# Rework of the gate scratch layout, the second input norm's statistics, and the final fold of the far-token sums

A Trainium2 kernel in raw Bass, reviewed for correctness before it was run.

## The reference

~~~python
import jax, jax.numpy as jnp
from jax import lax
import numpy as np
D_MODEL = 2048
BATCH = 1
SEQ = 512
DEPTH = 1
CHUNK = 64
D_MIX = D_MODEL
SB_HEADS = 8
SB_HEAD_DIM = 128
SB_WIDTH = SB_HEADS * SB_HEAD_DIM
SB_BLOCK = 128
SG_GROUPS = 8
SG_WIDTH = D_MIX - SB_WIDTH
SG_GROUP_DIM = SG_WIDTH // SG_GROUPS
SG_BLOCK = 128
IN_WIDTH = 3 * SB_WIDTH + 2 * SG_WIDTH
PEER_HEADS = 8
PEER_N_KEYS = 128
PEER_N_EXPERTS = PEER_N_KEYS * PEER_N_KEYS
PEER_KEY_DIM = 128
PEER_TOPK = 16
PEER_TOKEN_BLOCK = 128
RMS_EPS = 1e-6
kernel_name = 'hybrid_stickbreak_gmlp_peer'
def rms_norm(x, gain=None):
    xf = x.astype(jnp.float32)
    y = xf * lax.rsqrt(jnp.mean(xf * xf, axis=-1, keepdims=True) + RMS_EPS)
    if gain is not None:
        y = y * gain.astype(jnp.float32)
    return y.astype(x.dtype)
def stick_breaking_attention(q, k, v):
    b, s, h, d = q.shape
    scale = d ** -0.5
    outs = []
    for i in range(s // SB_BLOCK):
        start, end = i * SB_BLOCK, (i + 1) * SB_BLOCK
        z = jnp.einsum('bqhd,bkhd->bhqk', q[:, start:end], k[:, :end]).astype(jnp.float32) * scale
        t_pos = start + jnp.arange(SB_BLOCK)[:, None]
        s_pos = jnp.arange(end)[None, :]
        strict = s_pos < t_pos
        log_rem = jnp.where(strict, jax.nn.log_sigmoid(-z), 0.0)
        tail = lax.cumsum(log_rem, axis=3, reverse=True) - log_rem
        w = jnp.where(strict, jnp.exp(jax.nn.log_sigmoid(z) + tail), 0.0)
        outs.append(jnp.einsum('bhqk,bkhd->bqhd', w.astype(v.dtype), v[:, :end]))
    return jnp.concatenate(outs, axis=1)
def chunked_spatial_gating(u, v, w_s, b_s, g_v):
    b, s, g, c = u.shape
    n = s // SG_BLOCK
    chunk_id = jnp.arange(SG_BLOCK) // CHUNK
    mask = chunk_id[:, None] >= chunk_id[None, :]
    w = jnp.where(mask[None], w_s, 0.0).astype(v.dtype)
    vb = rms_norm(v, g_v).reshape(b, n, SG_BLOCK, g, c)
    mixed = jnp.einsum('gpq,bnqgc->bnpgc', w, vb) + b_s.T[None, None, :, :, None].astype(v.dtype)
    return u * mixed.reshape(b, s, g, c)
def peer_ffn(h, w_query, sub_keys, expert_u, expert_v):
    b, s, d = h.shape
    t = b * s
    hf = h.reshape(t, d)
    q = rms_norm((hf @ w_query).reshape(t, PEER_HEADS, 2 * PEER_KEY_DIM))
    q = q.reshape(t, PEER_HEADS, 2, PEER_KEY_DIM)
    s1 = jnp.einsum('thk,nk->thn', q[:, :, 0], sub_keys[0]).astype(jnp.float32)
    s2 = jnp.einsum('thk,nk->thn', q[:, :, 1], sub_keys[1]).astype(jnp.float32)
    v1, i1 = lax.top_k(s1, PEER_TOPK)
    v2, i2 = lax.top_k(s2, PEER_TOPK)
    n_cand = PEER_TOPK * PEER_TOPK
    cand_score = (v1[..., :, None] + v2[..., None, :]).reshape(t, PEER_HEADS, n_cand)
    cand_idx = (i1[..., :, None] * PEER_N_KEYS + i2[..., None, :]).reshape(t, PEER_HEADS, n_cand)
    top_score, top_pos = lax.top_k(cand_score, PEER_TOPK)
    expert_idx = jnp.take_along_axis(cand_idx, top_pos, axis=-1)
    gate = jax.nn.softmax(top_score, axis=-1)
    nb = t // PEER_TOKEN_BLOCK
    k_tot = PEER_HEADS * PEER_TOPK
    def block(args):
        hb, idx, gb = args
        u_sel = jnp.take(expert_u, idx, axis=0)
        act = jax.nn.gelu(jnp.einsum('tkd,td->tk', u_sel, hb).astype(jnp.float32), approximate=False) * gb
        v_sel = jnp.take(expert_v, idx, axis=0)
        return jnp.einsum('tk,tkd->td', act.astype(hb.dtype), v_sel)
    out = lax.map(block, (hf.reshape(nb, PEER_TOKEN_BLOCK, d),
                          expert_idx.reshape(nb, PEER_TOKEN_BLOCK, k_tot),
                          gate.reshape(nb, PEER_TOKEN_BLOCK, k_tot)))
    return out.reshape(b, s, d)
def setup_inputs(seed: int = 0) -> dict:
    key = jax.random.key(seed)
    ks = jax.random.split(key, 16)
    f32 = jnp.float32
    nrm = lambda k, shape, scale: jax.random.normal(k, shape, f32) * scale
    gain = lambda k, shape: 1.0 + 0.02 * jax.random.normal(k, shape, f32)
    return {
        'x': jax.random.normal(ks[0], (BATCH, SEQ, D_MODEL), f32),
        'norm_mix': gain(ks[1], (DEPTH, D_MODEL)),
        'w_in': nrm(ks[2], (DEPTH, D_MODEL, IN_WIDTH), D_MODEL ** -0.5),
        'q_norm': gain(ks[3], (DEPTH, SB_HEAD_DIM)),
        'k_norm': gain(ks[4], (DEPTH, SB_HEAD_DIM)),
        'sg_norm': gain(ks[5], (DEPTH, SG_GROUPS, SG_GROUP_DIM)),
        'sg_w': nrm(ks[6], (DEPTH, SG_GROUPS, SG_BLOCK, SG_BLOCK), SG_BLOCK ** -0.5),
        'sg_b': 1.0 + 0.1 * jax.random.normal(ks[7], (DEPTH, SG_GROUPS, SG_BLOCK), f32),
        'out_norm_sb': gain(ks[8], (DEPTH, SB_WIDTH)),
        'out_norm_sg': gain(ks[9], (DEPTH, SG_WIDTH)),
        'w_out': nrm(ks[10], (DEPTH, D_MIX, D_MODEL), D_MIX ** -0.5),
        'norm_ffn': gain(ks[11], (DEPTH, D_MODEL)),
        'peer_w_query': nrm(ks[12], (DEPTH, D_MODEL, PEER_HEADS * 2 * PEER_KEY_DIM), D_MODEL ** -0.5),
        'peer_sub_keys': nrm(ks[13], (DEPTH, 2, PEER_N_KEYS, PEER_KEY_DIM), PEER_KEY_DIM ** -0.5),
        'peer_u': nrm(ks[14], (DEPTH, PEER_N_EXPERTS, D_MODEL), D_MODEL ** -0.5),
        'peer_v': nrm(ks[15], (DEPTH, PEER_N_EXPERTS, D_MODEL), PEER_HEADS ** -0.5),
    }
def reference(x, norm_mix, w_in, q_norm, k_norm, sg_norm, sg_w, sg_b, out_norm_sb, out_norm_sg,
              w_out, norm_ffn, peer_w_query, peer_sub_keys, peer_u, peer_v):
    b, s, _ = x.shape
    for layer in range(DEPTH):
        h = rms_norm(x, norm_mix[layer])
        proj = h @ w_in[layer]
        q, k, v, u_g, v_g = jnp.split(
            proj, [SB_WIDTH, 2 * SB_WIDTH, 3 * SB_WIDTH, 3 * SB_WIDTH + SG_WIDTH], axis=-1)
        q = rms_norm(q.reshape(b, s, SB_HEADS, SB_HEAD_DIM), q_norm[layer])
        k = rms_norm(k.reshape(b, s, SB_HEADS, SB_HEAD_DIM), k_norm[layer])
        v = v.reshape(b, s, SB_HEADS, SB_HEAD_DIM)
        y_sb = stick_breaking_attention(q, k, v).reshape(b, s, SB_WIDTH)
        u_g = jax.nn.gelu(u_g, approximate=False).reshape(b, s, SG_GROUPS, SG_GROUP_DIM)
        v_g = jax.nn.gelu(v_g, approximate=False).reshape(b, s, SG_GROUPS, SG_GROUP_DIM)
        y_sg = chunked_spatial_gating(u_g, v_g, sg_w[layer], sg_b[layer], sg_norm[layer]).reshape(b, s, SG_WIDTH)
        y = jnp.concatenate([rms_norm(y_sb, out_norm_sb[layer]), rms_norm(y_sg, out_norm_sg[layer])], axis=-1)
        x = x + y @ w_out[layer]
        h2 = rms_norm(x, norm_ffn[layer])
        x = x + peer_ffn(h2, peer_w_query[layer], peer_sub_keys[layer], peer_u[layer], peer_v[layer])
    return x
_drawn_inputs = setup_inputs
def setup_inputs(seed=0):
    import zlib
    import numpy as np
    out = dict(_drawn_inputs(seed))
    spreads = {}
    factors = {'q_norm': 5.451,
     'k_norm': 5.368,
     'sg_norm': 4.2,
     'out_norm_sb': 3.449,
     'out_norm_sg': 3.451,
     'norm_ffn': 3.034}
    for name, (base, spread) in spreads.items():
        noise = np.random.default_rng([zlib.crc32(name.encode()), seed]).standard_normal(out[name].shape)
        drawn = base * np.exp(spread * noise) if base else spread * noise
        out[name] = __import__('jax').numpy.asarray(drawn.astype(out[name].dtype))
    for name, factor in factors.items():
        out[name] = (out[name] * factor).astype(out[name].dtype)
    return out
~~~

## The kernel before

This version passed the check below.

Parts that the change does not touch are left out, as marked.

~~~python
from contextlib import ExitStack
import concourse.bass as bass
from concourse import mybir
ALU = mybir.AluOpType
ACT = mybir.ActivationFunctionType
AX_X = mybir.AxisListType.X
F32 = mybir.dt.float32
F32R = mybir.dt.float32r
U32 = mybir.dt.uint32
P = 128
SEQ = 512
D = 2048
KD = D // P
HEADS = 8
HD = 128
WIDTH = HEADS * HD
NBANK = 8
BANK = 512
EPS = 1e-6
BIG = 1.0e30
PH = 8
NK = 128
TOPK = 16
NEG = -3.0e38
PIECE = 2048
KQ = 4
GROUP = 4
N_GROUPS = NK // GROUP
SCALE = float(HD) ** -0.5
NB = SEQ - P
TB = NB // P
G2 = 64
NEAR = NB - G2
HALVES = P // G2
GSTEP = 64
BATCHES = NEAR // GSTEP
G_PARTS = 4
PRE = 72
PRE_GROUPS = PRE // GROUP
IN_ORDER = (0, 1, 2, 3, 4, 5, 8, 9, 6, 7)
Q_PART, K_PART, V_PART, G_PART, U_PART = range(5)
IN_A, IN_B0, OUT_A, IN_B1, QUERY_A, IN_B2, OUT_B, QUERY_B, AHEAD = 0, 40, 44, 60, 62, 78, 112, 128, 144
DOWN = AHEAD + PRE
BOTH = DOWN + GROUP * (PRE_GROUPS - 1)
LAST = BOTH + 2 * GROUP * (N_GROUPS - PRE_GROUPS)
N_PIECES = LAST + GROUP
V_BOTH = GROUP * (PRE_GROUPS - 1)
# ... lines 48 to 53 left out
SLOT = [n % 4 if n < IN_B2 else (n - IN_B2) % 3 if n < AHEAD else (n - AHEAD) % 4 for n in range(N_PIECES)]
USE = [SLOT[:n + 1].count(SLOT[n]) for n in range(N_PIECES)]
USE0 = [SLOT[:AHEAD].count(s) for s in range(4)]
WIDE_END = 36
PLACE = [5 + n % 6 - 4 if n < WIDE_END and n % 6 >= 4 else n % 6 if n < WIDE_END else 4 if SLOT[n] == 3 and n >= AHEAD
         else SLOT[n] for n in range(N_PIECES)]
PREV_AT = [max([m for m in range(max(0, n - 200), n) if PLACE[m] == PLACE[n]], default=-1) for n in range(N_PIECES)]
POOL_A = range(IN_B2, 92)
# ... lines 62 to 71 left out
ROWS = [("u", s) for s in range(P)] + [("v", s) for s in range(P)] + [("out", 0), ("h", 0)] + \
       [("u2", s) for s in range(G2)] + [("v2", s) for s in range(G2)]
N_ROWS = len(ROWS)
ROWS_AT = [0] * N_PIECES
ATTEND_ROWS = (2, 2, 2, 2, 2, 2, 2, 0)
AHEAD_TILE = 12
HOT_FIRST = 3 * AHEAD_TILE + 1
RETRIEVE_ROWS = (4, 8, 12, 16, 20)
N_HOT = NEAR // 4
HOT_RING = 3
HOT_BATCH = (4, 4, 4, 4, 0, 0)
HOT_ROWS = (1, 0, 1, 0, 2, 2)
HOT_AT = [0] * PRE
for _i in range(len(HOT_BATCH) * BATCHES):
    HOT_AT[HOT_FIRST + _i] = HOT_BATCH[_i % len(HOT_BATCH)]
HOT_END = HOT_FIRST + len(HOT_BATCH) * BATCHES
BATCH_END = [HOT_FIRST + len(HOT_BATCH) * _b + 3 for _b in range(BATCHES)]
# ... lines 89 to 108 left out
ROW_POS = [n for n in range(N_PIECES) for _ in range(ROWS_AT[n])]
# ... lines 110 to 118 left out
ROW_BUF, ROW_PREV = row_buffers()
ROW_FULL = [sum(32 if ROWS[q][0] == "h" else 16 for q in range(r + 1) if ROW_BUF[q] == ROW_BUF[r])
            for r in range(N_ROWS)]
ROW_LAG = 3
def gather_lag(n):
    return 2 if n >= DOWN else ROW_LAG
U_BATCH = 32
(IN_NORM_A, IN_NORM_B, MIX_NORM_A, FFN_NORM_A, MIX_NORM_B, FFN_NORM_B) = range(6)
def layer(nc, x, nm, nf, ny, qn, kn, sgn, sgw, sgb, keys, w_in, w_out, w_q, pu, u_rows, pv, v_rows, nf_row, out):
    gates = nc.dram_tensor("gates_scratch", (NK // 2, NK, BATCHES, 2, GSTEP), F32).ap()
    spill = nc.dram_tensor("gelu_scratch", (PRE, P, NEAR), F32).ap()
    x1_d = nc.dram_tensor("x1_scratch", (SEQ, D), F32).ap()
    h2_d = nc.dram_tensor("h2_scratch", (G2, D), F32).ap()
    def at(name, shape, dt, kb):
        return nc.alloc_sbuf_tensor_at(name, shape, dt, offset=16512 + int(kb * 1024))
    places = (0, 16, 32, 164, 96, 60, 76)
    ring_hi = [at(f"ring_hi_{s}", [P, PIECE], F32R, kb) for s, kb in enumerate(places)]
    ring_raw = [at(f"ring_raw_{s}", [P, PIECE], F32, kb + 8) for s, kb in enumerate(places)]
    ring_lo = [at(f"ring_lo_{s}", [P, PIECE], F32R, kb + 8) for s, kb in enumerate(places)]
    def place(n):
        return PLACE[n]
    bT_hi = at("bT_hi", [P, KD, NB], F32R, 48)
    bT_lo = at("bT_lo", [P, KD, NB], F32R, 72)
    aT_hi = at("aT_hi", [P, KD, P], F32R, 132)
    aT_lo = at("aT_lo", [P, KD, P], F32R, 140)
    junk_in = at("junk_in", [P, D], F32, 48)
    qTA = at("qTA", [P, HEADS, P], F32, 48)
    sptA = at("sptA", [P, HEADS, P], F32, 52)
    spA = at("spA", [P, HEADS, P], F32, 56)
    x0B = at("x0B", [P, TB, D], F32, 96)
    gA = at("gA", [P, WIDTH], F32, 120)
    sgwA = at("sgwA", [P, HEADS, P], F32, 124)
    sgnA = at("sgnA", [P, WIDTH], F32, 128)
    xA = at("xA", [P, D], F32, 148)
    kT0 = at("kT0", [P, HEADS, P], F32, 156)
    vA = at("vA", [P, WIDTH], F32, 160)
# ... lines 155 to 241 left out
    statB = part(72).rearrange("p (s t h) -> p s t h", s=3, t=TB)
    def ss_of(stage, n):
        return ss[:, 8 * stage:8 * stage + n]
    with ExitStack() as ctx:
        ps = ctx.enter_context(nc.psum_tensor("ps", [P, NBANK, BANK], F32))
        def sem(name):
            return ctx.enter_context(nc.semaphore(name))
# ... lines 249 to 287 left out
        g_loaded = [sem(f"gates_loaded_{q}") for q in range(2)]
        gin_loaded = [sem(f"gelu_loaded_{b}") for b in range(2)]
        act_made, ahi_made, alo_made = sem("act_made"), sem("a_hi_made"), sem("a_lo_made")
        d_made, y_added = sem("down_done"), sem("expert_y_added")
        gathered = [sem(f"gathered_{b}") for b in range(5)]
        row_used, far_gelu, far_weight = sem("row_used"), sem("far_gelu"), sem("far_weight")
        in_psum = sem("gelu_in_psum")
        s_out0, acc_copied, fold_made, folded, fin, s_stored = (sem("out_a_stored"), sem("acc_copied"), sem("fold_made"),
                                                               sem("folded"), sem("out_added"), sem("out_stored"))
        s_xend, fin_turned = sem("x_end_loaded"), sem("fin_turned")
        block = ctx.enter_context(nc.Block())
        def wait_piece(eng, n):
            eng.wait_ge(freed[SLOT[n]], USE[n])
        def gate_part(b, g):
            n = NK // 2 // G_PARTS
            return (gates.rearrange("h j b i t -> j h b (i t)")[:, g * n:(g + 1) * n, b, :],
                    gbuf[:].rearrange("p (h i) t -> p h (i t)", i=2)[:, g * n:(g + 1) * n, :])
        def z_of(n):
            first = 1 + 3 * (n % 2)
            return ps[:, first:first + 3, :].rearrange("p b n -> p (b n)")
        def y_bank(n):
            return 7 * (n % 2)
        def turn_bank(n, j):
            return 7 * ((n + 1 + j) % 2)
        def mix_bank(h):
            return 7 * ((h // 2 + 1 + h) % 2)
        def bcast(ap, shape, *axes):
            for a in axes:
                ap = ap.unsqueeze(a)
            return ap.broadcast_to(shape)
        acc = ps[:, 4:8, :].rearrange("p b n -> p (b n)")
        TURN_BANKS = {IN_NORM_A: (2, 3, 4, 5), MIX_NORM_A: (5, 6, 7, 0), FFN_NORM_A: (2, 3, 4, 0),
                      IN_NORM_B: (2, 3, 4, 5), MIX_NORM_B: (0, 1, 2, 3), FFN_NORM_B: (0, 1, 2, 3)}
        GAIN_OF = {IN_NORM_A: 0, IN_NORM_B: 0, MIX_NORM_A: 1, MIX_NORM_B: 1, FFN_NORM_A: 2, FFN_NORM_B: 2}
        SQ_A = {0: 4, 1: 8, 2: 12, 3: 16, 6: 20, 7: 24}
        SQ_B = {0: 36, 1: 48, 2: 60, 3: 72, 6: 84, 7: 96}
        SP_A, SP_B = {Q_PART: 0, K_PART: 1, G_PART: 2}, {Q_PART: 0, K_PART: 1, G_PART: 2}
        ZB = {0: ((0, 0, TB * P),), 1: ((512, 0, TB * P),), 2: ((896, P, P), (1024, 2 * P, P)),
# ... lines 326 to 335 left out
        def _(sp_eng):
            cursor = [0]
            def load_upto(last):
                while cursor[0] <= min(last, N_PIECES - 1):
                    n = cursor[0]
# ... lines 341 to 366 left out
                        src = pv[n - DOWN]
                    elif n < LAST:
                        m = (n - BOTH) // 2
                        src = pv[V_BOTH + m] if (n - BOTH) % 2 else pu[PRE + m]
                    else:
                        src = pv[NK - GROUP + n - LAST]
                    sp_eng.dma_start(ring_raw[place(n)][:], src).then_inc(full[SLOT[n]], 16)
            by_tile = x.rearrange("(t p) d -> p t d", p=P)
            sp_eng.dma_start(xA[:], x[0:P, :]).then_inc(s_xa, 16)
            load_upto(3)
            sp_eng.dma_start(sgwA[:], sgw).then_inc(s_sgp, 16)
            sp_eng.dma_start(sgnA[:], sgn).then_inc(s_sgp, 16)
            load_upto(7)
            sp_eng.dma_start(x0B[:], by_tile[:, 1:4, :]).then_inc(s_xb, 16)
            load_upto(62)
            sp_eng.wait_ge(o_a, 4)
            sp_eng.dma_start(x1_d[0:P, :], xA[:]).then_inc(x1_stored, 16)
            load_upto(79)
            sp_eng.wait_ge(freed[3], USE[75])
            sp_eng.dma_start(nfA[:], nf_row).then_inc(s_nf, 16)
            load_upto(OUT_B + 2)
            sp_eng.dma_start(sgwB[:], sgw).then_inc(s_sgp, 16)
            sp_eng.dma_start(sgnB[:], sgn).then_inc(s_sgp, 16)
            sp_eng.wait_ge(pv_done, HEADS)
            sp_eng.wait_ge(qk_normed, 2 * HEADS)
            sp_eng.dma_start(x1B[:], by_tile[:, 1:4, :]).then_inc(s_x1b, 16)
            load_upto(OUT_B + 5)
            sp_eng.wait_ge(mixed, HEADS)
# ... lines 395 to 399 left out
            sp_eng.wait_ge(h3_made, 1)
            sp_eng.dma_start(h2_d, x1B[P - G2:P, TB - 1, :]).then_inc(h3_stored, 16)
            load_upto(AHEAD + 2)
            sp_eng.wait_ge(x1_stored, 32)
            sp_eng.wait_ge(turned[FFN_NORM_B], KD)
            sp_eng.wait_ge(sb_done, 4)
            for b in range(BATCHES):
                load_upto(AHEAD + BATCH_END[b] + 4)
                sp_eng.wait_ge(g_out, 16 * (b + 1))
                for g in range(G_PARTS // 2):
                    sp_eng.dma_start(*gate_part(b, g)).then_inc(g_stored, 16)
            load_upto(DOWN - 2)
            def load_gates(q):
                if q >= 2:
                    sp_eng.wait_ge(act_made, 2 * q - 2)
                sp_eng.dma_start(g_pair[q % 2][:], gates[q].rearrange("j b i t -> j (b i t)"))\
                      .then_inc(g_loaded[q % 2], 16)
            def load_gelu(i):
                sp_eng.wait_ge(ahead_stored[i % 2], 16 * (i // 2 + 1))
                if i >= 2:
                    sp_eng.wait_ge(in_psum, i - 1)
                sp_eng.dma_start(g_in[i % 2][:], spill[i]).then_inc(gin_loaded[i % 2], 16)
            sp_eng.wait_ge(g_stored, 16 * G_PARTS * BATCHES)
            for i in range(2):
                load_gates(i)
# ... lines 425 to 439 left out
                if m % 2 == 0 and PRE + m + 2 < NK:
                    load_gates((PRE + m) // 2 + 1)
                load_upto(BOTH + 2 * m + 5)
            wait_piece(sp_eng, LAST - 2)
            for t in range(3):
                sp_eng.dma_start(x_end[t][:], x1_d[(t + 1) * P:(t + 2) * P, :]).then_inc(s_xend, 16)
            sp_eng.dma_start(x_end[3][0:G2, :], x1_d[SEQ - G2:SEQ, :]).then_inc(s_xend, 16)
            for c in range(GROUP):
                cols = slice(c * BANK, (c + 1) * BANK)
                for t in range(3):
                    n = P if t < 2 else NEAR - 2 * P
                    sp_eng.wait_ge(fin, 3 * c + t + 1)
                    sp_eng.dma_start(out[(t + 1) * P:(t + 1) * P + n, cols], x_end[t][0:n, cols])\
                          .then_inc(s_stored, 16)
            sp_eng.wait_ge(fin, 3 * GROUP + 1)
            sp_eng.dma_start(out[SEQ - G2:SEQ, :], x_end[3][0:G2, :]).then_inc(s_stored, 16)
            sp_eng.wait_ge(s_stored, 16 * (3 * GROUP + 1))
            sp_eng.wait_ge(s_out0, 16)
        @block.gpsimd
        def _(pool):
            made = [0]
            def const(ins):
                made[0] += 1
                ins.then_inc(s_const, 1)
                pool.wait_ge(s_const, made[0])
# ... lines 465 to 495 left out
            def gather(r):
# ... lines 497 to 523 left out
                else:
                    pool.wait_ge(h3_stored, 16)
                    for h in range(HALVES):
                        pool.dma_start(dst[h * G2:(h + 1) * G2, :], h2_d).then_inc(gathered[b], 16)
            pool.wait_ge(far_sel, 2)
            pool.wait_ge(h_far_made, 1)
# ... lines 530 to 545 left out
        def _(act):
            cursor = [0]
            def hi_upto(last):
                while cursor[0] <= last:
# ... lines 550 to 552 left out
                    act.activation(ring_hi[place(n)][:], ring_raw[place(n)][:], ACT.Copy).then_inc(hi_ok[SLOT[n]], 1)
            def root(stage, n):
                act.wait_ge(var_made, stage + 1)
                act.activation(ss_of(stage, n), ss_of(stage, n), ACT.Sqrt).then_inc(rooted, 1)
            def turn_hi_a(stage):
                for k in range(KD):
                    act.wait_ge(turned[stage], k // 4 * 4 + 4)
                    act.activation(aT_hi[:, k, :], ps[:, TURN_BANKS[stage][k // 4], (k % 4) * P:(k % 4 + 1) * P],
                                   ACT.Copy, scale=gains[:, GAIN_OF[stage], k:k + 1]).then_inc(t_hi[stage], 1)
            def turn_hi_b(stage, first, end):
                for k in range(first, end):
                    act.wait_ge(turned[stage], k + 1)
                    act.activation(bT_hi[:, k, :], ps[:, TURN_BANKS[stage][k % 4], 0:NB], ACT.Copy,
                                   scale=gains[:, GAIN_OF[stage], k:k + 1]).then_inc(t_hi[stage], 1)
            squares = [0]
            def square_head(src, dst, n):
# ... lines 569 to 571 left out
                act.activation(sq[:].rearrange("p a n -> p (a n)")[:, j * HD:(j + 1) * HD], src, ACT.Square,
                               accum_out=dst).then_inc(sq_made, 1)
                squares[0] += 1
            out_a = {Q_PART: qA, K_PART: kA, V_PART: vA, G_PART: gA, U_PART: uA}
# ... lines 576 to 612 left out
            act.wait_ge(s_xa, 16)
            act.activation(junk_in[:], xA[:], ACT.Square, accum_out=ss_of(IN_NORM_A, 1)).then_inc(row_sq[IN_NORM_A], 1)
            root(IN_NORM_A, 1)
            hi_upto(1)
            act.wait_ge(s_par, 16 * 7)
            turn_hi_a(IN_NORM_A)
            for i in range(10):
                if i < 9:
                    hi_upto(4 * i + 5)
                    evac_a(i)
                if i == 1:
                    act.wait_ge(s_xb, 16)
                    act.wait_ge(row_sq[IN_NORM_A], 1)
                    for t in range(TB):
                        act.activation(junk_in[:], x0B[:, t, :], ACT.Square, accum_out=ss_of(IN_NORM_B, 3)[:, t:t + 1])\
                           .then_inc(row_sq[IN_NORM_B], 1)
                        act.wait_ge(row_sq[IN_NORM_B], t + 1)
                    root(IN_NORM_B, TB)
                elif i == 3:
                    act.wait_ge(st_var, 1)
                    act.activation(statA[:, 0:2, :], statA[:, 0:2, :], ACT.Sqrt).then_inc(st_root, 1)
                elif i == 5:
                    act.wait_ge(qkT_a, 8)
                    act.activation(qTA[:], ps[:, 4:6, :].rearrange("p b (h n) -> p (b h) n", h=4), ACT.Copy, scale=qgain)\
                       .then_inc(qkT_a_out, 1)
                    act.wait_ge(qkT_a, 16)
                    act.activation(kT0[:], ps[:, 6:8, :].rearrange("p b (h n) -> p (b h) n", h=4), ACT.Copy, scale=kgain)\
                       .then_inc(qkT_a_out, 1)
                elif i == 6:
                    zA = ps[:, 2:4, :].rearrange("p b (h n) -> p (b h) n", h=4)
                    act.wait_ge(z_a, 1)
                    act.activation(sptA[:], zA, ACT.Abs).then_inc(z_a_ln, 1)
                    act.wait_ge(z_a_ln, 1)
                    act.activation(sptA[:], sptA[:], ACT.Exp, scale=-1.0).then_inc(z_a_ln, 1)
                    act.wait_ge(z_a_ln, 2)
                    act.activation(sptA[:], sptA[:], ACT.Ln, bias=1.0).then_inc(z_a_ln, 1)
                elif i == 7:
                    act.wait_ge(st_var, 2)
# ... lines 651 to 653 left out
                elif i == 8:
# ... lines 655 to 657 left out
                    act.activation(junkA[:], qA[:], ACT.Square, accum_out=ss_of(MIX_NORM_A, 2)[:, 0:1])\
                       .then_inc(row_sq[MIX_NORM_A], 1)
                    turn_hi_b(IN_NORM_B, 0, 8)
                    hi_upto(39)
# ... lines 662 to 665 left out
            act.wait_ge(gated_a, HEADS)
            act.wait_ge(row_sq[MIX_NORM_A], 1)
            act.activation(junkA[:], uA[:], ACT.Square, accum_out=ss_of(MIX_NORM_A, 2)[:, 1:2])\
               .then_inc(row_sq[MIX_NORM_A], 1)
            root(MIX_NORM_A, 2)
            hi_upto(45)
            turn_hi_a(MIX_NORM_A)
            evac_b(0)
            for c in range(4):
                hi_upto(OUT_A + 4 * c + 5)
                act.wait_ge(o_a, c + 1)
                act.wait_ge(row_sq[MIX_NORM_A], 2)
                if c >= 2:
                    act.wait_ge(row_sq[FFN_NORM_A], c - 1)
                act.activation(junkA[:, (c % 2) * BANK:(c % 2 + 1) * BANK], xA[:, c * BANK:(c + 1) * BANK], ACT.Square,
                               accum_out=ss_part[:, c:c + 1]).then_inc(row_sq[FFN_NORM_A], 1)
            root(FFN_NORM_A, 1)
            hi_upto(63)
            turn_hi_a(FFN_NORM_A)
            SA_BANK = (4, 0, 4, 0)
# ... lines 686 to 695 left out
            for c in range(4):
# ... lines 697 to 703 left out
                if c == 0:
                    act.wait_ge(row_sq[FFN_NORM_A], 4)
                else:
                    act.wait_ge(qa_turned, c)
                act.activation(qrA[:, c % 2, :], ps[:, 1 + c % 2, :], ACT.Copy).then_inc(qa_out, 1)
                for h in range(2):
                    if c >= 2:
                        act.wait_ge(qa_sq, 2 * c + h - 3)
                    act.activation(junkQ[:, 2 * (c % 2) + h, :], ps[:, 1 + c % 2, 256 * h:256 * h + 256], ACT.Square,
                                   accum_out=rqA[:, 2 * c + h:2 * c + h + 1]).then_inc(qa_sq, 1)
            hi_upto(80)
            copy_q_turned(3)
# ... lines 716 to 733 left out
            def square_y(half, t, n):
                act.wait_ge(row_sq[MIX_NORM_B], n)
                act.activation(junkB[:], projB[(Q_PART, U_PART)[half]][:, t, :], ACT.Square,
                               accum_out=ss_of(MIX_NORM_B, 6)[:, half * TB + t:half * TB + t + 1])\
                   .then_inc(row_sq[MIX_NORM_B], 1)
            def softplus_parts(n):
                z = z_of(n)[:, 0:1152]
                act.wait_ge(z_done, n + 1)
                act.activation(sp_t[:, n % 2, :], z, ACT.Abs).then_inc(z_step, 1)
                act.wait_ge(z_step, 2 * n + 1)
                act.activation(sp_t[:, n % 2, :], sp_t[:, n % 2, :], ACT.Exp, scale=-1.0).then_inc(z_step, 1)
                act.wait_ge(z_step, 2 * n + 2)
                act.activation(sp_t[:, n % 2, :], sp_t[:, n % 2, :], ACT.Ln, bias=1.0).then_inc(z_ln, 1)
# ... lines 747 to 787 left out
            FAR_GELUS = []
# ... lines 789 to 861 left out
            def a_hi_of(i, src):
                g, c = i // GROUP, i % GROUP
                act.wait_ge(act_made, i + 1)
                if i == 0:
                    act.wait_ge(g_stored, 16 * G_PARTS * BATCHES)
                act.activation(a_hi[:, g % 2, c, :], src, ACT.Copy).then_inc(ahi_made, 1)
            jj = 0
# ... lines 869 to 890 left out
            for i in range(GROUP, PRE):
                v = i - GROUP
                n = DOWN + v
                act.wait_ge(y_added, 4 * v + 1)
                act.wait_ge(alo_made, GROUP)
                gelu_to_psum(i, i % 4)
# ... lines 897 to 912 left out
            wait_piece(act, LAST - 2)
            act.activation(acc_out[:], acc, ACT.Copy).then_inc(acc_copied, 1)
        @block.vector
        def _(dve):
            cursor = [0]
            def lo_upto(last):
                while cursor[0] <= last:
                    n = cursor[0]
# ... lines 921 to 925 left out
                    dve.tensor_tensor(ring_lo[s][:], ring_raw[s][:], ring_hi[s][:].bitcast(F32), ALU.subtract)\
                       .then_inc(lo_ok[SLOT[n]], 1)
            def inverse_rms(stage, n, width, n_sq, diagonals=True):
                dve.wait_ge(row_sq[stage], n_sq)
                s = ss_of(stage, n)
                dve.tensor_scalar(s, s, 1.0 / width, EPS, ALU.mult, ALU.add).then_inc(var_made, 1)
                dve.wait_ge(rooted, stage + 1)
                dve.reciprocal(s, s).then_inc(inverted, 1)
                dve.wait_ge(inverted, stage + 1)
            def diagonals(stage, n):
                for j in range(n):
                    dve.tensor_scalar(diag[:, j, :], ident[:], ss_of(stage, n)[:, j:j + 1], None, ALU.mult)\
# ... lines 938 to 952 left out
            def invert_stats(st, n_sq):
                dve.wait_ge(sq_made, n_sq)
                dve.tensor_scalar(st, st, 1.0 / HD, EPS, ALU.mult, ALU.add).then_inc(st_var, 1)
                stats[0] += 1
                dve.wait_ge(st_root, stats[0])
                dve.reciprocal(st, st).then_inc(st_inv, 1)
                dve.wait_ge(st_inv, stats[0])
            dve.wait_ge(s_const, 10)
            inverse_rms(IN_NORM_A, 1, D, 1)
            diagonals(IN_NORM_A, 1)
            lo_upto(1)
            dve.wait_ge(s_par, 16 * 7)
            turn_lo_a(IN_NORM_A)
            dve.wait_ge(s_sgp, 32)
            dve.memset(sgwA[64:128, :, 0:64], 0.0).then_inc(s_sgm, 1)
            dve.tensor_scalar(qgain, qgain, SCALE, None, ALU.mult).then_inc(s_sgm, 1)
            lo_upto(9)
            inverse_rms(IN_NORM_B, TB, D, TB)
            dve.wait_ge(turned[IN_NORM_A], KD)
            diagonals(IN_NORM_B, TB)
            lo_upto(17)
            invert_stats(statA[:, 0:2, :], SQ_A[3])
            for j, src in ((0, qA), (1, kA)):
                heads = src[:].rearrange("p (h c) -> p h c", h=HEADS)
                dve.tensor_tensor(heads, heads, bcast(statA[:, j, :], [P, HEADS, HD], 2), ALU.mult).then_inc(qk_a, 1)
            zA = ps[:, 2:4, :].rearrange("p b (h n) -> p (b h) n", h=4)
            lo_upto(29)
            dve.wait_ge(z_a_ln, 3)
            dve.scalar_tensor_tensor(out=spA[:], in0=zA, scalar=0.0, in1=sptA[:], op0=ALU.max, op1=ALU.add)\
               .then_inc(sp_a, 1)
            dve.wait_ge(sp_a, 1)
            dve.tensor_tensor(spA[:], spA[:], bcast(keep[:], [P, HEADS, P], 1), ALU.mult).then_inc(sp_a, 1)
            lo_upto(33)
            dve.wait_ge(tails_a, 1)
            dve.tensor_tensor(zA, zA, bcast(block_m[:], [P, HEADS, P], 1), ALU.add).then_inc(zb_a, 1)
            invert_stats(statA[:, 2, :], SQ_A[7])
            for h in range(HEADS):
                cols = slice(h * HD, (h + 1) * HD)
                dve.scalar_tensor_tensor(out=gA[:, cols], in0=gA[:, cols], scalar=statA[:, 2, h:h + 1],
                                         in1=sgnA[:, cols], op0=ALU.mult, op1=ALU.mult).then_inc(vb_a, 1)
            lo_upto(37)
            turn_lo_b(IN_NORM_B, 0, 8)
            lo_upto(39)
            turn_lo_b(IN_NORM_B, 8, KD)
            lo_upto(43)
            dve.wait_ge(in_out_a, 10)
# ... lines 999 to 1004 left out
            inverse_rms(MIX_NORM_A, 2, WIDTH, 2)
            dve.wait_ge(turned[IN_NORM_B], KD)
            diagonals(MIX_NORM_A, 2)
            lo_upto(45)
            turn_lo_a(MIX_NORM_A)
            for c in range(4):
                lo_upto(OUT_A + 4 * c + 5)
                wait_piece(dve, OUT_A + 4 * c + 3)
                col = xA[:, c * BANK:(c + 1) * BANK]
                dve.tensor_tensor(col, ps[:, (c + 1) % 2, :], col, ALU.add).then_inc(o_a, 1)
            dve.wait_ge(row_sq[FFN_NORM_A], 4)
            dve.tensor_reduce(ss_of(FFN_NORM_A, 1), ss_part[:, 0:4], AX_X, ALU.add).then_inc(row_sq[FFN_NORM_A], 1)
            inverse_rms(FFN_NORM_A, 1, D, 5)
            dve.wait_ge(turned[MIX_NORM_A], KD)
            diagonals(FFN_NORM_A, 1)
            lo_upto(63)
            turn_lo_a(FFN_NORM_A)
            lo_upto(77)
            dve.wait_ge(qa_sq, 8)
            dve.tensor_scalar(rqA, rqA, 1.0 / (2 * HD), EPS, ALU.mult, ALU.add).then_inc(rq_var, 1)
            dve.wait_ge(rq_root, 1)
            dve.reciprocal(rqA, rqA).then_inc(rq_inv, 1)
            dve.wait_ge(s_nf, 16)
            dve.wait_ge(sa_done, 4)
# ... lines 1029 to 1032 left out
            STEPS = 23
# ... lines 1034 to 1230 left out
            for n in range(QUERY_B, AHEAD):
                lo_upto(min(n + 2, AHEAD - 1))
                if n == QUERY_B + 1:
                    dve.wait_ge(s_nf, 32)
                    dve.wait_ge(x1_stored, 32)
                    dve.wait_ge(turned[FFN_NORM_B], KD)
                    dve.scalar_tensor_tensor(out=x1B[:, TB - 1, :], in0=x1B[:, TB - 1, :],
                                             scalar=ss_of(FFN_NORM_B, TB)[:, TB - 1:TB], in1=nfB[:], op0=ALU.mult,
# ... lines 1239 to 1241 left out
            dve.tensor_scalar(rqB, ps[:, 3, 0:TB * PH].rearrange("p (t h) -> p t h", t=TB), -1.0 / (2 * HD), EPS,
                              ALU.mult, ALU.add).then_inc(rq_var, 1)
            dve.wait_ge(rq_root, 2)
            dve.reciprocal(rqB, rqB).then_inc(rq_inv, 1)
            dve.wait_ge(rq_inv, 2)
            dve.wait_ge(sb_out, 12)
# ... lines 1248 to 1303 left out
            def v_piece(v):
                return DOWN + v if v < V_BOTH else BOTH + 2 * (v - V_BOTH) + 1 if v < NK - GROUP else LAST + v - NK + GROUP
            def add_y(v, j):
                dst, src = yT[:, 4 * (v % 4) + j, :], ps[:, (v + 1 + j) % 4, 0:NEAR]
                if j < 3:
# ... lines 1309 to 1311 left out
                if v < GROUP:
                    dve.tensor_copy(dst, src).then_inc(y_added, 1)
                else:
                    dve.tensor_tensor(dst, src, dst, ALU.add).then_inc(y_added, 1)
            for i in range(GROUP, PRE):
                v = i - GROUP
# ... lines 1318 to 1331 left out
            for m in range(NK - PRE):
# ... lines 1333 to 1335 left out
                rows_step(ROWS_AT[n])
                dve.wait_ge(gelu_made, i + 3)
                gate(i, ps[:, m % 4, 0:NEAR], i // 4 + 1)
                gated_lo(i, ps[:, m % 4, 0:NEAR])
                add_y(v, 0)
                rows_step(ROWS_AT[n + 1])
                add_y(v, 1)
                add_y(v, 2)
            dve.tensor_tensor(fold[:], ident[:, 0:G2], ident[:, P - G2:P], ALU.add).then_inc(fold_made, 1)
            def add_out(c):
                for t in range(3):
                    n = P if t < 2 else NEAR - 2 * P
                    dve.wait_ge(s_xend, 64)
                    dve.wait_ge(fin_turned, 3 * c + t + 1)
                    col = x_end[t][0:n, c * BANK:(c + 1) * BANK]
                    dve.tensor_tensor(col, ps[0:n, 4 + t, :], col, ALU.add).then_inc(fin, 1)
            for c in range(GROUP):
                v = NK - GROUP + c
                add_y(v - 1, 3)
                lo_upto(min(LAST + c + 1, N_PIECES - 1))
                if c >= 2:
                    add_out(c - 2)
                for j in range(3):
                    add_y(v, j)
            add_y(NK - 1, 3)
            add_out(2)
            add_out(3)
            dve.wait_ge(folded, 1)
            dve.tensor_tensor(x_end[3][0:G2, :], ps[0:G2, 0:4, :].rearrange("p b n -> p (b n)"), x_end[3][0:G2, :],
                              ALU.add).then_inc(fin, 1)
        @block.tensor
        def _(pe):
            def turn_a(stage, n_diag, block_of):
                pe.wait_ge(normed[stage], n_diag)
                for k in range(KD):
                    src, dg = block_of(k)
                    pe.matmul(ps[:, TURN_BANKS[stage][k // 4], (k % 4) * P:(k % 4 + 1) * P], src, dg,
                              start=True, stop=True).then_inc(turned[stage], 1)
            def turn_b(stage, n_diag, block_of, first, end):
                pe.wait_ge(normed[stage], n_diag)
                for k in range(first, end):
                    if k >= 4:
                        pe.wait_ge(t_lo[stage], k - 3)
                    for t in range(TB):
                        src, dg = block_of(k, t)
                        last = pe.matmul(ps[:, TURN_BANKS[stage][k % 4], t * P:(t + 1) * P], src, dg,
                                         start=True, stop=True)
                    last.then_inc(turned[stage], 1)
            def piece_a(n, kq, bank):
                s = place(n)
# ... lines 1386 to 1412 left out
            for i in range(10):
# ... lines 1414 to 1417 left out
                for kq in range(KQ):
                    if i == 0:
                        pe.wait_ge(t_lo[IN_NORM_A], 4 * kq + 4)
                    if i == 9 and kq == 2:
                        turn_b(IN_NORM_B, TB, lambda k, t: (x0B[:, t, k * P:(k + 1) * P], diag[:, t, :]), 8, KD)
                    piece_a(IN_A + 4 * i + kq, kq, i % 2)
                if i == 5:
                    pe.wait_ge(t_lo[IN_NORM_A], KD)
                    for j, src in ((0, qA), (1, kA)):
                        pe.wait_ge(qk_a, j + 1)
# ... lines 1428 to 1442 left out
                elif i == 8:
                    pe.wait_ge(w_a, 1)
                    for h in range(HEADS):
                        last = pe.matmul(ps[:, 5 + h // 4, (h % 4) * P:(h % 4 + 1) * P], sptA[:, h, :],
                                         vA[:, h * HD:(h + 1) * HD], start=True, stop=True)
                    last.then_inc(pv_a, 1)
                    pe.wait_ge(y_a, 1)
                    turn_b(IN_NORM_B, TB, lambda k, t: (x0B[:, t, k * P:(k + 1) * P], diag[:, t, :]), 0, 8)
            pe.wait_ge(t_lo[IN_NORM_B], KD)
            in_b_piece(0, 0)
            in_b_piece(0, 1)
            pe.wait_ge(s_sgm, 1)
            for h in range(HEADS):
                pe.wait_ge(vb_a, h + 1)
                pe.matmul(ps[:, 6 + h // 4, (h % 4) * P:(h % 4 + 1) * P], sgwA[:, h, :], gA[:, h * HD:(h + 1) * HD],
                          start=True, stop=True).then_inc(mix_a, 1)
            in_b_piece(0, 2)
            in_b_piece(0, 3)
            turn_a(MIX_NORM_A, 2, lambda k: ((qA, uA)[k // HEADS][:, k % HEADS * P:(k % HEADS + 1) * P],
                                             diag[:, k // HEADS, :]))
            for c in range(4):
# ... lines 1464 to 1473 left out
            SA_BANK = (4, 0, 4, 0)
# ... lines 1475 to 1515 left out
            def mix(h):
                pe.wait_ge(vb_made, TB * (h + 1))
                pe.matmul(ps[:, mix_bank(h), 0:NB].rearrange("p (t c) -> p t c", t=TB), sgwB[:, h, :],
                          projB[G_PART][:, :, h * HD:(h + 1) * HD], start=True, stop=True).then_inc(mixed, 1)
            def key_block(n, b):
                return kT0[:, n, :] if b == 0 else qkT[:, n % 2, 1, (b - 1) * P:b * P]
# ... lines 1522 to 1688 left out
            def down(s, use, v4, c, par, own=None):
                hi, lo = ring_hi[place(AHEAD + s)], ring_lo[place(AHEAD + s)]
                pe.wait_ge(lo_ok[SLOT[AHEAD + s]], use)
                for j in range(4):
                    if j == 3 and own is not None:
                        pe.wait_ge(alo_made, own)
                    else:
                        pe.wait_ge(y_added, v4 + ((j + 1) % 4 + 1))
                    dst = ps[:, (c + 1 + j) % 4, 0:NEAR]
                    for e in range(GROUP):
# ... lines 1699 to 1709 left out
            def both_group(g, par):
                for c in range(GROUP):
                    su, sv = (2 * c) % 4, (2 * c + 1) % 4
                    more = (2 * c) // 4
                    base = (BOTH - AHEAD) // 4 + 1 + more - 2 * PRE_GROUPS
                    pe.wait_ge(y_added, 16 * g + (4 * c - 19 + 4))
                    up(su, 2 * g + (USE0[su] + base), c)
                    if c == 0:
                        pe.wait_ge(alo_made, 4 * g)
                    down(sv, 2 * g + (USE0[sv] + base), 16 * g + (4 * c - 16), c, par, own=4 * g + (c + 1))
            with pe.Fori(0, (PRE_GROUPS - 1) // 2) as r:
                down_group(2 * r, 0)
                down_group(2 * r + 1, 1)
            with pe.Fori(PRE_GROUPS - 2, PRE_GROUPS - 1) as g:
                down_group(g, (PRE_GROUPS - 2) % 2)
            with pe.Fori(PRE_GROUPS // 2, N_GROUPS // 2) as r:
                both_group(2 * r, 1)
                both_group(2 * r + 1, 0)
            def turn_out(c):
                pe.wait_ge(y_added, 4 * (NK - GROUP + c) + 8)
                if c == 0:
                    pe.wait_ge(acc_copied, 1)
                else:
                    pe.wait_ge(fin, 3 * c)
                for t in range(3):
                    n = P if t < 2 else NEAR - 2 * P
                    for j in range(4):
                        last = pe.transpose(ps[0:n, 4 + t, j * P:(j + 1) * P], yT[:, 4 * c + j, t * P:t * P + n], ident[:])
                    last.then_inc(fin_turned, 1)
            pe.wait_ge(alo_made, NK)
            for c in range(GROUP):
                n = LAST + c
                down((n - AHEAD) % 4, USE[n], 4 * (NK - GROUP + c), c, 1)
                if c:
                    turn_out(c - 1)
            turn_out(GROUP - 1)
            pe.wait_ge(acc_copied, 1)
            pe.wait_ge(fold_made, 1)
            for b in range(4):
                last = pe.matmul(ps[0:G2, b, :], fold[:], acc_out[:, b * BANK:(b + 1) * BANK], start=True, stop=True)
            last.then_inc(folded, 1)
def kernel(x, norm_mix, w_in, q_norm, k_norm, sg_norm, sg_w, sg_b, out_norm_sb, out_norm_sg,
           w_out, norm_ffn, peer_w_query, peer_sub_keys, peer_u, peer_v):
    import numpy as np
    import concourse.bacc as bacc
    from concourse.bass_utils import run_bass_kernel_spmd
    def laid(a, *axes):
        return np.ascontiguousarray(np.transpose(a, axes) if axes else a)
    def pieces(w):
        n = w.shape[1] // BANK
# ... lines 1760 to 1785 left out
    args = [nc.dram_tensor(n, a.shape, mybir.dt.from_np(a.dtype), kind="ExternalInput").ap()
            for n, a in arrays.items()]
    out = nc.dram_tensor("y", (SEQ, D), F32, kind="ExternalOutput").ap()
# ... lines 1789 to 1792 left out
~~~

## The change

The gate scratch in DRAM becomes batch-major, so each store writes long contiguous runs per partition and the pair load gathers five 512-byte runs. The sums of squares for the last three token tiles move from ScalarE to VectorE and into a later slot, so the first weight pieces load ahead of `x0B`, `sgwA` and `sgnA`. At the end, the fold of the two far-token halves is split into four one-bank steps in PSUM bank 7, interleaved with the last down projections. The output transposes start per `yT` row instead of waiting for all four rows.

~~~diff
--- before.py
+++ after.py
@@ -124,9 +124,9 @@
     return 2 if n >= DOWN else ROW_LAG
 U_BATCH = 32
 (IN_NORM_A, IN_NORM_B, MIX_NORM_A, FFN_NORM_A, MIX_NORM_B, FFN_NORM_B) = range(6)
 def layer(nc, x, nm, nf, ny, qn, kn, sgn, sgw, sgb, keys, w_in, w_out, w_q, pu, u_rows, pv, v_rows, nf_row, out):
-    gates = nc.dram_tensor("gates_scratch", (NK // 2, NK, BATCHES, 2, GSTEP), F32).ap()
+    gates = nc.dram_tensor("gates_scratch", (BATCHES, NK, NK // 2, 2, GSTEP), F32).ap()
     spill = nc.dram_tensor("gelu_scratch", (PRE, P, NEAR), F32).ap()
     x1_d = nc.dram_tensor("x1_scratch", (SEQ, D), F32).ap()
     h2_d = nc.dram_tensor("h2_scratch", (G2, D), F32).ap()
     def at(name, shape, dt, kb):
@@ -141,8 +141,9 @@
     bT_lo = at("bT_lo", [P, KD, NB], F32R, 72)
     aT_hi = at("aT_hi", [P, KD, P], F32R, 132)
     aT_lo = at("aT_lo", [P, KD, P], F32R, 140)
     junk_in = at("junk_in", [P, D], F32, 48)
+    junk_x = at("junk_x", [P, D], F32, 120)
     qTA = at("qTA", [P, HEADS, P], F32, 48)
     sptA = at("sptA", [P, HEADS, P], F32, 52)
     spA = at("spA", [P, HEADS, P], F32, 56)
     x0B = at("x0B", [P, TB, D], F32, 96)
@@ -293,15 +294,16 @@
         row_used, far_gelu, far_weight = sem("row_used"), sem("far_gelu"), sem("far_weight")
         in_psum = sem("gelu_in_psum")
         s_out0, acc_copied, fold_made, folded, fin, s_stored = (sem("out_a_stored"), sem("acc_copied"), sem("fold_made"),
                                                                sem("folded"), sem("out_added"), sem("out_stored"))
+        folded_out = sem("folded_out")
         s_xend, fin_turned = sem("x_end_loaded"), sem("fin_turned")
         block = ctx.enter_context(nc.Block())
         def wait_piece(eng, n):
             eng.wait_ge(freed[SLOT[n]], USE[n])
         def gate_part(b, g):
             n = NK // 2 // G_PARTS
-            return (gates.rearrange("h j b i t -> j h b (i t)")[:, g * n:(g + 1) * n, b, :],
+            return (gates[b].rearrange("j h i t -> j h (i t)")[:, g * n:(g + 1) * n, :],
                     gbuf[:].rearrange("p (h i) t -> p h (i t)", i=2)[:, g * n:(g + 1) * n, :])
         def z_of(n):
             first = 1 + 3 * (n % 2)
             return ps[:, first:first + 3, :].rearrange("p b n -> p (b n)")
@@ -372,13 +374,14 @@
                         src = pv[NK - GROUP + n - LAST]
                     sp_eng.dma_start(ring_raw[place(n)][:], src).then_inc(full[SLOT[n]], 16)
             by_tile = x.rearrange("(t p) d -> p t d", p=P)
             sp_eng.dma_start(xA[:], x[0:P, :]).then_inc(s_xa, 16)
-            load_upto(3)
+            load_upto(17)
+            sp_eng.dma_start(x0B[:], by_tile[:, 1:4, :]).then_inc(s_xb, 16)
+            load_upto(27)
+            sp_eng.wait_ge(row_sq[IN_NORM_B], TB)
             sp_eng.dma_start(sgwA[:], sgw).then_inc(s_sgp, 16)
             sp_eng.dma_start(sgnA[:], sgn).then_inc(s_sgp, 16)
-            load_upto(7)
-            sp_eng.dma_start(x0B[:], by_tile[:, 1:4, :]).then_inc(s_xb, 16)
             load_upto(62)
             sp_eng.wait_ge(o_a, 4)
             sp_eng.dma_start(x1_d[0:P, :], xA[:]).then_inc(x1_stored, 16)
             load_upto(79)
@@ -411,9 +414,10 @@
             load_upto(DOWN - 2)
             def load_gates(q):
                 if q >= 2:
                     sp_eng.wait_ge(act_made, 2 * q - 2)
-                sp_eng.dma_start(g_pair[q % 2][:], gates[q].rearrange("j b i t -> j (b i t)"))\
+                sp_eng.dma_start(g_pair[q % 2][:].rearrange("p (b n) -> p b n", b=BATCHES),
+                                 gates[:, :, q, :, :].rearrange("b j i t -> j b (i t)"))\
                       .then_inc(g_loaded[q % 2], 16)
             def load_gelu(i):
                 sp_eng.wait_ge(ahead_stored[i % 2], 16 * (i // 2 + 1))
                 if i >= 2:
@@ -445,15 +449,16 @@
                 sp_eng.dma_start(x_end[t][:], x1_d[(t + 1) * P:(t + 2) * P, :]).then_inc(s_xend, 16)
             sp_eng.dma_start(x_end[3][0:G2, :], x1_d[SEQ - G2:SEQ, :]).then_inc(s_xend, 16)
             for c in range(GROUP):
                 cols = slice(c * BANK, (c + 1) * BANK)
+                if c == GROUP - 1:
+                    sp_eng.wait_ge(folded_out, GROUP)
+                    sp_eng.dma_start(out[SEQ - G2:SEQ, :], x_end[3][0:G2, :]).then_inc(s_stored, 16)
                 for t in range(3):
                     n = P if t < 2 else NEAR - 2 * P
                     sp_eng.wait_ge(fin, 3 * c + t + 1)
                     sp_eng.dma_start(out[(t + 1) * P:(t + 1) * P + n, cols], x_end[t][0:n, cols])\
                           .then_inc(s_stored, 16)
-            sp_eng.wait_ge(fin, 3 * GROUP + 1)
-            sp_eng.dma_start(out[SEQ - G2:SEQ, :], x_end[3][0:G2, :]).then_inc(s_stored, 16)
             sp_eng.wait_ge(s_stored, 16 * (3 * GROUP + 1))
             sp_eng.wait_ge(s_out0, 16)
         @block.gpsimd
         def _(pool):
@@ -619,17 +624,9 @@
             for i in range(10):
                 if i < 9:
                     hi_upto(4 * i + 5)
                     evac_a(i)
-                if i == 1:
-                    act.wait_ge(s_xb, 16)
-                    act.wait_ge(row_sq[IN_NORM_A], 1)
-                    for t in range(TB):
-                        act.activation(junk_in[:], x0B[:, t, :], ACT.Square, accum_out=ss_of(IN_NORM_B, 3)[:, t:t + 1])\
-                           .then_inc(row_sq[IN_NORM_B], 1)
-                        act.wait_ge(row_sq[IN_NORM_B], t + 1)
-                    root(IN_NORM_B, TB)
-                elif i == 3:
+                if i == 3:
                     act.wait_ge(st_var, 1)
                     act.activation(statA[:, 0:2, :], statA[:, 0:2, :], ACT.Sqrt).then_inc(st_root, 1)
                 elif i == 5:
                     act.wait_ge(qkT_a, 8)
@@ -637,8 +634,9 @@
                        .then_inc(qkT_a_out, 1)
                     act.wait_ge(qkT_a, 16)
                     act.activation(kT0[:], ps[:, 6:8, :].rearrange("p b (h n) -> p (b h) n", h=4), ACT.Copy, scale=kgain)\
                        .then_inc(qkT_a_out, 1)
+                    root(IN_NORM_B, TB)
                 elif i == 6:
                     zA = ps[:, 2:4, :].rearrange("p b (h n) -> p (b h) n", h=4)
                     act.wait_ge(z_a, 1)
                     act.activation(sptA[:], zA, ACT.Abs).then_inc(z_a_ln, 1)
@@ -962,22 +960,33 @@
             diagonals(IN_NORM_A, 1)
             lo_upto(1)
             dve.wait_ge(s_par, 16 * 7)
             turn_lo_a(IN_NORM_A)
-            dve.wait_ge(s_sgp, 32)
-            dve.memset(sgwA[64:128, :, 0:64], 0.0).then_inc(s_sgm, 1)
             dve.tensor_scalar(qgain, qgain, SCALE, None, ALU.mult).then_inc(s_sgm, 1)
-            lo_upto(9)
-            inverse_rms(IN_NORM_B, TB, D, TB)
-            dve.wait_ge(turned[IN_NORM_A], KD)
-            diagonals(IN_NORM_B, TB)
             lo_upto(17)
             invert_stats(statA[:, 0:2, :], SQ_A[3])
             for j, src in ((0, qA), (1, kA)):
                 heads = src[:].rearrange("p (h c) -> p h c", h=HEADS)
                 dve.tensor_tensor(heads, heads, bcast(statA[:, j, :], [P, HEADS, HD], 2), ALU.mult).then_inc(qk_a, 1)
             zA = ps[:, 2:4, :].rearrange("p b (h n) -> p (b h) n", h=4)
+            dve.wait_ge(s_xb, 16)
+            for t in range(TB):
+                lo_upto(20 + t)
+                if t:
+                    dve.wait_ge(row_sq[IN_NORM_B], t)
+                x_t = x0B[:, t, :]
+                dve.tensor_tensor_reduce(out=junk_x[:], in0=x_t, in1=x_t, scale=1.0, scalar=0.0, op0=ALU.mult,
+                                         op1=ALU.add, accum_out=ss_of(IN_NORM_B, TB)[:, t:t + 1])\
+                   .then_inc(row_sq[IN_NORM_B], 1)
+            dve.wait_ge(row_sq[IN_NORM_B], TB)
+            dve.tensor_scalar(ss_of(IN_NORM_B, TB), ss_of(IN_NORM_B, TB), 1.0 / D, EPS, ALU.mult, ALU.add)\
+               .then_inc(var_made, 1)
             lo_upto(29)
+            dve.wait_ge(rooted, IN_NORM_B + 1)
+            dve.reciprocal(ss_of(IN_NORM_B, TB), ss_of(IN_NORM_B, TB)).then_inc(inverted, 1)
+            dve.wait_ge(inverted, IN_NORM_B + 1)
+            dve.wait_ge(turned[IN_NORM_A], KD)
+            diagonals(IN_NORM_B, TB)
             dve.wait_ge(z_a_ln, 3)
             dve.scalar_tensor_tensor(out=spA[:], in0=zA, scalar=0.0, in1=sptA[:], op0=ALU.max, op1=ALU.add)\
                .then_inc(sp_a, 1)
             dve.wait_ge(sp_a, 1)
@@ -985,8 +994,10 @@
             lo_upto(33)
             dve.wait_ge(tails_a, 1)
             dve.tensor_tensor(zA, zA, bcast(block_m[:], [P, HEADS, P], 1), ALU.add).then_inc(zb_a, 1)
             invert_stats(statA[:, 2, :], SQ_A[7])
+            dve.wait_ge(s_sgp, 32)
+            dve.memset(sgwA[64:128, :, 0:64], 0.0).then_inc(s_sgm, 1)
             for h in range(HEADS):
                 cols = slice(h * HD, (h + 1) * HD)
                 dve.scalar_tensor_tensor(out=gA[:, cols], in0=gA[:, cols], scalar=statA[:, 2, h:h + 1],
                                          in1=sgnA[:, cols], op0=ALU.mult, op1=ALU.mult).then_inc(vb_a, 1)
@@ -1341,8 +1352,13 @@
                 rows_step(ROWS_AT[n + 1])
                 add_y(v, 1)
                 add_y(v, 2)
             dve.tensor_tensor(fold[:], ident[:, 0:G2], ident[:, P - G2:P], ALU.add).then_inc(fold_made, 1)
+            def add_folded(c):
+                dve.wait_ge(s_xend, 64)
+                dve.wait_ge(folded, c + 1)
+                col = x_end[3][0:G2, c * BANK:(c + 1) * BANK]
+                dve.tensor_tensor(col, ps[0:G2, 7, :], col, ALU.add).then_inc(folded_out, 1)
             def add_out(c):
                 for t in range(3):
                     n = P if t < 2 else NEAR - 2 * P
                     dve.wait_ge(s_xend, 64)
@@ -1354,16 +1370,17 @@
                 add_y(v - 1, 3)
                 lo_upto(min(LAST + c + 1, N_PIECES - 1))
                 if c >= 2:
                     add_out(c - 2)
-                for j in range(3):
+                for j in range(2):
                     add_y(v, j)
+                if c:
+                    add_folded(c - 1)
+                add_y(v, 2)
             add_y(NK - 1, 3)
             add_out(2)
+            add_folded(3)
             add_out(3)
-            dve.wait_ge(folded, 1)
-            dve.tensor_tensor(x_end[3][0:G2, :], ps[0:G2, 0:4, :].rearrange("p b n -> p (b n)"), x_end[3][0:G2, :],
-                              ALU.add).then_inc(fin, 1)
         @block.tensor
         def _(pe):
             def turn_a(stage, n_diag, block_of):
                 pe.wait_ge(normed[stage], n_diag)
@@ -1450,9 +1467,9 @@
                     turn_b(IN_NORM_B, TB, lambda k, t: (x0B[:, t, k * P:(k + 1) * P], diag[:, t, :]), 0, 8)
             pe.wait_ge(t_lo[IN_NORM_B], KD)
             in_b_piece(0, 0)
             in_b_piece(0, 1)
-            pe.wait_ge(s_sgm, 1)
+            pe.wait_ge(s_sgm, 2)
             for h in range(HEADS):
                 pe.wait_ge(vb_a, h + 1)
                 pe.matmul(ps[:, 6 + h // 4, (h % 4) * P:(h % 4 + 1) * P], sgwA[:, h, :], gA[:, h * HD:(h + 1) * HD],
                           start=True, stop=True).then_inc(mix_a, 1)
@@ -1725,30 +1742,35 @@
             with pe.Fori(PRE_GROUPS // 2, N_GROUPS // 2) as r:
                 both_group(2 * r, 1)
                 both_group(2 * r + 1, 0)
             def turn_out(c):
-                pe.wait_ge(y_added, 4 * (NK - GROUP + c) + 8)
                 if c == 0:
                     pe.wait_ge(acc_copied, 1)
                 else:
                     pe.wait_ge(fin, 3 * c)
-                for t in range(3):
-                    n = P if t < 2 else NEAR - 2 * P
-                    for j in range(4):
+                for j in range(4):
+                    pe.wait_ge(y_added, 4 * (NK - GROUP + c) + 5 + j)
+                    for t in range(3):
+                        n = P if t < 2 else NEAR - 2 * P
                         last = pe.transpose(ps[0:n, 4 + t, j * P:(j + 1) * P], yT[:, 4 * c + j, t * P:t * P + n], ident[:])
-                    last.then_inc(fin_turned, 1)
+                        if j == 3:
+                            last.then_inc(fin_turned, 1)
+            def fold_acc(c):
+                if c == 0:
+                    pe.wait_ge(acc_copied, 1)
+                    pe.wait_ge(fold_made, 1)
+                else:
+                    pe.wait_ge(folded_out, c)
+                pe.matmul(ps[0:G2, 7, :], fold[:], acc_out[:, c * BANK:(c + 1) * BANK], start=True, stop=True)\
+                    .then_inc(folded, 1)
             pe.wait_ge(alo_made, NK)
             for c in range(GROUP):
                 n = LAST + c
                 down((n - AHEAD) % 4, USE[n], 4 * (NK - GROUP + c), c, 1)
                 if c:
                     turn_out(c - 1)
+                fold_acc(c)
             turn_out(GROUP - 1)
-            pe.wait_ge(acc_copied, 1)
-            pe.wait_ge(fold_made, 1)
-            for b in range(4):
-                last = pe.matmul(ps[0:G2, b, :], fold[:], acc_out[:, b * BANK:(b + 1) * BANK], start=True, stop=True)
-            last.then_inc(folded, 1)
 def kernel(x, norm_mix, w_in, q_norm, k_norm, sg_norm, sg_w, sg_b, out_norm_sb, out_norm_sg,
            w_out, norm_ffn, peer_w_query, peer_sub_keys, peer_u, peer_v):
     import numpy as np
     import concourse.bacc as bacc
~~~

## The check

The check is the build for the chip, then a run in the instruction-level simulator with its race detector on. The run must end, and the outputs must be finite and agree with the reference within bounds. The ways it can end:

A. it passes
B. a data race: two accesses to the same memory (SBUF, PSUM or DRAM) that nothing orders, a PSUM bank conflict among them
C. a semaphore race: a wait that different increments can meet, or an increment or clear that is not ordered with a wait and can change what the wait sees
D. deadlock or hang: instructions wait on each other for ever, whether the build finds the cycle, the simulator stops, or the run times out
E. NaN or inf turns up in an output or on the way
F. wrong values: finite, but they differ from the reference by more than the check allows
G. a read of memory that was never written or still holds another tile's data, or an access out of bounds
H. the build refuses the kernel: no space, an operand or instruction that the hardware rules do not allow, or a check of the builder such as low-precision accumulation
I. the chip stops the program with an error

## The review, before the run

**`junk_x` (120–128 KB).** This is the riskiest placement, because it covers `gA` (120–124) and `sgwA` (124–128).
- `sgwA`: SP now issues its DMA only after `sp_eng.wait_ge(row_sq[IN_NORM_B], TB)`, which the third `tensor_tensor_reduce` raises. This is ordered.
- `gA`: first written by `evac_a(6)`. ScalarE has by then passed `root(IN_NORM_B, TB)` at i = 5, which waits for `var_made` ≥ 2. VectorE raises that only after all three reductions. This is ordered.
- `x0B` ends at 120, so there is no overlap. Successive writes of `junk_x` are separated by `dve.wait_ge(row_sq[IN_NORM_B], t)`.
- `junk_in` followed by `qTA`/`sptA`: the removed self-wait is replaced by `root(IN_NORM_A)`, whose `var_made` follows `row_sq[IN_NORM_A]`.

**Deadlock in the first phase.**
- `x0B` is issued after `load_upto(17)`. With six places, that needs pieces through 11 freed (i ≤ 2), and none of that needs `x0B`.
- VectorE's `lo_upto(20)` and `lo_upto(21)` need ScalarE's `hi_upto(21)` at i = 4.
- `lo_upto(22)` needs `hi_upto(25)` at i = 5, which follows `evac_a(4)`. That needs low parts through 19, which are already made.
- `var_made` = 2 precedes `lo_upto(29)`, and ScalarE's root precedes `hi_upto(29)`. There is no cycle.
- Loads through 27 need pieces through 21 freed. The late `s_sgp` wait is met by DMAs that depend on those loads and on `row_sq`.

**Counts in the first phase.** `var_made`, `rooted` and `inverted` still go 1, 2 in stage order. `s_sgm` is now 1 for `qgain` and 2 for the memset, and PE waits for 2. ScalarE's use of `qgain` at i = 5 still follows `qk_a` and the transposes. `x0B` reaches PE through `s_xb`, VectorE and `normed`.

**Gates.** BATCHES = 320/64 = 5. `gates[b]` is (128, 64, 2, 64), sliced 16 h at a time, which matches `gbuf` as [128, 16, 128]. The load is [128, 5, 128] on both sides, in the old b, i, t order within a row. The full `g_stored` count still precedes the loads. The new rearrange needs a two-dimensional `g_pair`, which the old DMA shape supports.

**`turn_out`.** After `add_y(v, j)`, `y_added` is 4v+5+j. This agrees with the old wait 4v+8 for j = 3 and with `down`'s bank-reuse waits. The new wait per j is exact. `fin_turned` still rises three times per c, each time after the last write to that bank. Reuse of banks 4–6 is held by `fin` ≥ 3c.

**Fold in bank 7.** `fold_acc(0)` waits for `acc_copied` and `fold_made`. Later folds wait for `folded_out` ≥ c, and VectorE reads after `folded` ≥ c+1. `down` uses banks 0–3 and `turn_out` uses 4–6, so bank 7 is private. Trace:
- PE: down0, fold0, down1, turn0, fold1 (needs `folded_out` 1), down2, turn1 (`fin` 3), fold2 (2), down3, turn2 (`fin` 6), fold3 (3), turn3 (`fin` 9).
- VectorE: `add_folded(0)` comes after `add_y` 0 and 1 of c = 1, so it needs only fold0 and down1.
- VectorE: `add_out(0)` precedes `add_folded(1)`, and `add_out(1)` precedes `add_folded(2)`. The tail is `add_out(2)`, `add_folded(3)`, `add_out(3)`.
- Every wait names an earlier step of the other engine.

`acc_copied` is now needed one `down` earlier. ScalarE's copy waits for piece LAST−2, which is freed before the final loop. Its remaining high parts need at most LAST−1 freed, which is also earlier.

**Final store.** `folded_out` = 4 precedes the store of `x_end[3]`. `fin` ends at 12, and there are 13 stores against the wait for 16·13. Rows 448–511 are disjoint from the other stores.

**Numerics.** The sum of 2048 squares is in fp32 and the fold arithmetic is unchanged.

Least trusted: `junk_x` over bytes whose other tenants are in omitted lines, together with the hidden ScalarE tail before `acc_copied`.

A 86%, B 5%, C 1%, D 3%, E 0.5%, F 1.5%, G 1%, H 1.5%, I 0.5%.

Forecast: A.

## The result

The version passed the check. It also gave the right result on a Trainium2 chip.

## Which parts matter

Each of these was run through the same check:

- the change without its part at lines 449 to 631 (from `for t in range(3):`) of the kernel before: deadlocked ("DeadlockException: Deadlock detected! / simulate(): machine quiescent with 64 timeline(s) still parked — deadlock: /   core 0 I-11160: parked on DeviceAcquire { device: Engine { engine: PE, component: WAIT_STAGE }, role: OTHER, parts: DeviceParts { mask: 65535, mode: 0 } }")
- the change without its part at lines 641 to 980 (from `elif i == 6:`) of the kernel before: deadlocked ("DeadlockException: Deadlock detected! / simulate(): machine quiescent with 65 timeline(s) still parked — deadlock: /   core 0 I-11037: parked on DeviceAcquire { device: Engine { engine: PE, component: WAIT_STAGE }, role: OTHER, parts: DeviceParts { mask: 65535, mode: 0 } }")
- the change without its part at lines 1454 to 1750 (from `pe.wait_ge(s_sgm, 1)`) of the kernel before: deadlocked ("DeadlockException: Deadlock detected! / simulate(): machine quiescent with 44 timeline(s) still parked — deadlock: /   core 0 I-10925: parked on SemWait { wait: SyncWait { sync_type: semaphore, id: 250, ant_name: Some("folded"), wait_mode: sem_ge_imm, wait_value: Some(1), wait_reg: None }, receive_overhead_ns: 7 }")

## Why

**Input statistics, SP and ScalarE.** SP now queues `x0B` behind `load_upto(17)`. `PLACE` puts pieces 16 and 10 in the same place, so that load needs the pieces of trips 0 to 2 consumed. In code order ScalarE reaches `hi_upto(9)` on trip 1 and makes parts 10 and 11 only on trip 2. Nothing on that path now waits for `x0B`, because the squares moved to VectorE.

The first left-out run kept ScalarE's `act.wait_ge(s_xb, 16)` at i == 1. By trace, ScalarE then waits there for `x0B`, and SP is inside `load_upto(17)` waiting for piece 10, whose high part comes only after that wait. The same run kept `sp_eng.wait_ge(fin, 3 * GROUP + 1)`, which would also never pass: `fin` now ends at 12. It deadlocked. The message names only PE's wait stage, so the message does not choose between the two. The trace puts the first one earlier.

**Input statistics, VectorE.** The second run kept the old VectorE order and dropped the new reductions. There `dve.wait_ge(s_sgp, 32)` comes before `lo_upto(9)`. SP's `sgwA` load comes after `load_upto(17)`, and piece 8 needs the place of piece 2, whose low part that `lo_upto(9)` would make. That is a cycle. Nothing would raise `row_sq[IN_NORM_B]` either. It deadlocked. The full change closes this by making the reductions before `lo_upto(29)` and by moving the `s_sgp` wait down to the memset. The sum is read only after `dve.wait_ge(row_sq[IN_NORM_B], TB)`. The Trainium skill's VectorE page says program order alone does not make such a same-engine read safe.

**`junk_x`.** It covers 120–128 KB, the bytes of `gA` and `sgwA`. The `sgwA` load follows `sp_eng.wait_ge(row_sq[IN_NORM_B], TB)`. ScalarE's part of `gA` follows `root(IN_NORM_B, TB)` at i == 5, which waits for `var_made`, raised after all three reductions. Dropping the `sgwA` wait would leave two unordered writers (not run). For `gA` a second order seems to exist: the low parts of trip 6's pieces, 24 to 27, are made by `lo_upto(29)`, after the reductions.

**Fold.** With offset 4, `add_y(v, j)` leaves `y_added` at 4v+5+j. This is worked from `down`'s bank waits. In the third run PE kept its old fold after `turn_out(GROUP - 1)`, and VectorE kept `add_folded(0)` ahead of `add_y(125, 2)`. PE's `down` for c = 2 passes j = 0 at 506, then needs 507 for j = 1, which is that `add_y`. VectorE waits for `folded` ≥ 1, and PE would raise it only later. The tool names exactly that wait: `Some("folded")`, value 1.

In the full change `fold_acc(0)` comes right after the first final `down`, so the wait is met. `folded` and `folded_out` alternate on bank 7, which neither `down` (0–3) nor `turn_out` (4–6) uses.

**Gates.** Store and load both index `gates` batch first, and `sp_eng.wait_ge(g_stored, 16 * G_PARTS * BATCHES)` still stands between them. The pass shows that the values agree.

**Not settled.** No run isolates the gate layout, `junk_x`, the moved memset, or `s_sgm` going to 2. For the last, `vb_a` is raised by later VectorE work, and the third run kept the wait at 1 and is reported only as the fold's deadlock, so whether the count of 2 was needed is open. The omitted loader, `evac_a` and ScalarE's tail are inferred from names and from the pass.

## On a chip

This version also gave the right result on a Trainium2 chip, as the result states. That closes the question for this run only. Freedom from PSUM collisions under other timings rests on the code's waits and its bank choice, since the Trainium skill's PSUM page says colliding engines are not arbitrated by the hardware.

## The review in hindsight

The review was right. What decided it was walking two engines side by side in code order at both risky ends. At the start it set `load_upto(17)` against ScalarE's trips: "none of that needs `x0B`". At the end it found that `add_folded(0)` "needs only fold0 and down1".

By trace the first left-out run deadlocks at the first of these couplings, though its message does not name it; the third stopped on the `folded` wait the review had traced. It also counted `fin` to 12, where the first run still waited for 13.

One question stayed open, without bearing on the outcome. The review rightly recorded that PE now waits for `s_sgm` at 2; it did not ask whether `vb_a` already gave that order. It ranked `junk_x` as least trusted. No run tested that placement alone, and the runs shown put the fragility in the order of waits.

## What to carry to other kernels

When a load or a sum moves later in one engine's stream, list every wait on it in the other engines and check that none sits ahead of work the load itself needs; two left-out runs deadlocked where such a wait remained or lost its producer. When a final step is split and interleaved, count the semaphore at the exact point where the consumer stops: the fold deadlocked when the producer stayed at the end while the consumer moved forward. When a producer leaves a semaphore, recheck every wait on its old total and carry the order that wait gave to the new semaphore; here the final store's wait on `fin` at 13 became a wait on `folded_out` at 4.
